# A change to a kernel

A Trainium2 kernel in Tile. Each change is traced through the code before it is run; then its result is given, and at the end why.

## The inputs

From the reference program:

~~~python
D_MODEL = 1024
BATCH = 1
SEQ = 512
DEPTH = 1
GRID_W = 64
HEAD_DIM = 64
N_Q_HEADS = 8
N_KV_HEADS = 2
Q_PER_KV = N_Q_HEADS // N_KV_HEADS
ATTN_WIDTH = N_Q_HEADS * HEAD_DIM
KV_WIDTH = N_KV_HEADS * HEAD_DIM
Q_BLOCK = 128
ROPE_THETA = 10000.0
AXIAL_DIM = HEAD_DIM // 2
SSD_D_INNER = D_MODEL
SSD_HEADDIM = 64
SSD_HEADS = SSD_D_INNER // SSD_HEADDIM
SSD_GROUPS = 2
SSD_HEADS_PER_GROUP = SSD_HEADS // SSD_GROUPS
SSD_STATE = 128
CONV_K = 5
CHUNK = 128
CONV_CH = SSD_D_INNER + 2 * SSD_GROUPS * SSD_STATE
N_BRANCH = 2
D_FF = ((8 * D_MODEL // 3 + 255) // 256) * 256
EPS = 1e-6
IN_SPLITS = (ATTN_WIDTH, KV_WIDTH, KV_WIDTH, SSD_D_INNER, CONV_CH, 2 * SSD_HEADS, N_BRANCH * D_MODEL)
D_IN_PROJ = sum(IN_SPLITS)
kernel_name = "hybrid_gqa_ssd_gated_sandwich_block"
_drawn_inputs = setup_inputs
def setup_inputs(seed: int = 0) -> dict:
    key = jax.random.key(seed)
    ks = jax.random.split(key, 24)
    L = DEPTH
    nrm = lambda k, shape, fan_in: jax.random.normal(k, shape, jnp.float32) * fan_in ** -0.5
    gain = lambda k, shape: 1.0 + 0.05 * jax.random.normal(k, shape, jnp.float32)
    dt0 = jnp.exp(jax.random.uniform(ks[6], (2, L, SSD_HEADS), jnp.float32, math.log(1e-3), math.log(1e-1)))
    dt_bias = dt0 + jnp.log(-jnp.expm1(-dt0))
    a_log = jnp.log(jax.random.uniform(ks[7], (2, L, SSD_HEADS), jnp.float32, 1.0, 16.0))
    return {
        "x": jax.random.normal(ks[0], (BATCH, SEQ, D_MODEL), jnp.float32),
        "w_in": nrm(ks[1], (L, D_MODEL, D_IN_PROJ), D_MODEL),
        "q_norm": gain(ks[2], (L, HEAD_DIM)),
        "k_norm": gain(ks[3], (L, HEAD_DIM)),
        "conv_w": nrm(ks[4], (L, CONV_K, CONV_CH), CONV_K),
        "conv_b": 0.02 * jax.random.normal(ks[5], (L, CONV_CH), jnp.float32),
        "dt_bias_f": dt_bias[0],
        "dt_bias_b": dt_bias[1],
        "a_log_f": a_log[0],
        "a_log_b": a_log[1],
        "d_skip": 1.0 + 0.1 * jax.random.normal(ks[8], (L, SSD_HEADS), jnp.float32),
        "ssd_norm": gain(ks[9], (L, SSD_D_INNER)),
        "w_attn_proj": nrm(ks[10], (L, ATTN_WIDTH, D_MODEL), ATTN_WIDTH),
        "w_ssd_proj": nrm(ks[11], (L, SSD_D_INNER, D_MODEL), SSD_D_INNER),
        "w_out": nrm(ks[12], (L, D_MODEL, D_MODEL), D_MODEL),
        "norm1_pre": gain(ks[13], (L, D_MODEL)),
        "norm1_post": gain(ks[14], (L, D_MODEL)),
        "norm2_pre": gain(ks[15], (L, D_MODEL)),
        "norm2_post": gain(ks[16], (L, D_MODEL)),
        "w_gate_up": nrm(ks[17], (L, D_MODEL, 2 * D_FF), D_MODEL),
        "w_down": nrm(ks[18], (L, D_FF, D_MODEL), D_FF),
    }
def setup_inputs(seed=0):
    import zlib
    import numpy as np
    out = dict(_drawn_inputs(seed))
    spreads = {}
    factors = {'q_norm': 8.0, 'k_norm': 8.0, 'conv_b': 2.845}
    for name, (base, spread) in spreads.items():
        noise = np.random.default_rng([zlib.crc32(name.encode()), seed]).standard_normal(out[name].shape)
        drawn = base * np.exp(spread * noise) if base else spread * noise
        out[name] = __import__('jax').numpy.asarray(drawn.astype(out[name].dtype))
    for name, factor in factors.items():
        out[name] = (out[name] * factor).astype(out[name].dtype)
    return out
~~~

## The kernel

This version passes the check below. Parts that the changes do not touch are left out, as marked.

~~~python
import numpy as np
from contextlib import ExitStack
from itertools import chain
import concourse.bass as bass
import concourse.tile as tile
from concourse import mybir
F32 = mybir.dt.float32
F32R = mybir.dt.float32r
BF16 = mybir.dt.bfloat16
I32 = mybir.dt.int32
U32 = mybir.dt.uint32
AF = mybir.ActivationFunctionType
ALU = mybir.AluOpType
AX = mybir.AxisListType
PSUM = bass.MemoryType.PSUM
DRAM = bass.MemoryType.DRAM
P = 128
D = 1024
S = 512
NT = S // P
KD = D // P
HD = 64
NQ = 8
NKV = 2
DFF = 2816
NF = DFF // P
EPS = 1e-6
NG = 2
XBH = 4
KVH = (0, 1, 3)
RBK = (5, 2)
RK = 5
XAT = (0, 0, 2, 4, 6, 8, 8, 8, 8)
WARM = 9
AHEAD = 2
C_TRIF, C_TRIB, C_ID, C_DEL, C_END = 0, 128, 256, 384, 392
R_DTB, R_AL, R_D, R_QK, R_END = 0, 32, 64, 80, 336
NPLAIN = 3
class Halves:
    def __init__(self, tiles):
        self.tiles = tiles
    def __getitem__(self, at):
        p, c = at
        i = c.start // 512
        return self.tiles[i][p, c.start - 512 * i : c.stop - 512 * i]
class Block:
    def __init__(self, ctx, tc, a, out):
        self.tc, self.nc, self.a, self.out = tc, tc.nc, a, out
        self.V, self.A, self.G, self.T = tc.nc.vector, tc.nc.scalar, tc.nc.gpsimd, tc.nc.tensor
        pool = lambda name, bufs, **kw: ctx.enter_context(tc.tile_pool(name=name, bufs=bufs, **kw))
        self.cp = pool("cp", 1)
        self.tp = pool("tp", 6)
        self.wp = pool("wp", 3)
        self.mp = pool("mp", 1)
        self.early = ExitStack()
        self.bp = self.early.enter_context(tc.tile_pool(name="bp", bufs=4))
        self.sp = self.early.enter_context(tc.tile_pool(name="sp", bufs=1))
        self.pp = pool("pp", 2, space=PSUM)
        self.dp = pool("dp", 1, space=DRAM)
        self.n = 0
        self.wseq, self.wraw, self.wready = self.weights(), [], []
    def nm(self, s):
        self.n += 1
        return f"{s}_{self.n}"
    SLOTS = {"x": 14, "z": 8, "q": 15, "t": 17, "e": 21}
    def slot(self, tag, shape, dt=F32, name="s"):
        pool = self.mp if tag == "t" else self.sp
        return pool.tile([P] + list(shape), dt, tag=tag, name=self.nm(name), bufs=self.SLOTS[tag])
    def const(self, shape, dt=F32, name="c"):
        n = self.nm(name)
        return self.cp.tile(list(shape), dt, tag=n, name=n)
    def tiny(self, n, name="t", dt=F32):
        return self.tp.tile([P, 16], dt, tag=name, name=self.nm(name))[:, :n]
    def ps(self, tag):
        return self.pp.tile([P, 512], F32, tag=tag, name=self.nm(tag))
    def load(self, dst, src):
        self.nc.sync.dma_start(dst, src)
    def weights(self):
        a = self.a
        for k0, kn in ((0, 3), (3, 3), (6, 2)):
            yield a["w_kv"][:, k0 : k0 + kn, :], kn * 288, "v" if k0 == 0 else "g"
        for j in range(12):
            yield a["w_xbc"][j], 1024, "g"
        for n in range(2):
            for i in range(4):
                yield a["w_z"][n, i], 1024, "g"
        for j in range(2 * KD):
            yield a["w_g"][j], 1024, "g"
        for j in range(KD):
            yield a["w_ap"][j], 512, "g"
        for j in range(KD):
            yield a["w_sp"][j], 1024, "g"
        for j in range(KD):
            yield a["w_o"][j], 1024, "gggggvvv"[j]
    def wload(self):
        c = next(self.wseq, None)
        if c is not None:
            src, n, lo = c
            raw = self.wp.tile([P, 1024], F32, tag="raw", name=self.nm("raw"))
            self.load(raw[:, :n], src)
            self.wraw.append((raw, n, lo))
    def wnext(self):
        while len(self.wready) <= AHEAD and self.presplit():
            pass
        return self.wready.pop(0)
    def presplit(self):
        if not self.wraw:
            self.wload()
        if not self.wraw:
            return False
        raw, n, lo = self.wraw.pop(0)
        e = self.V if lo == "v" else self.G
        h, l = (self.wp.tile([P, 1024], F32R, tag=s, name=self.nm(s), bufs=4) for s in ("whi", "wlo"))
        self.A.copy(h[:, :n], raw[:, :n])
        e.tensor_tensor(l[:, :n], raw[:, :n], h[:, :n].bitcast(F32), ALU.subtract)
        self.wready.append((h, l))
        return True
    def square_sum(self, dst, src, scale=1.0):
        j = self.tp.tile([P, 512], BF16, tag="junk", name=self.nm("junk"), bufs=1)
        self.A.activation(j, src, AF.Square, scale=scale, accum_out=dst)
    def row_rstd(self, ss, dst, sqrt=False):
        V = self.V
        s2 = ss.rearrange("p (t i) -> p t i", i=2)
        v = self.tiny(NT, "rv")
        V.tensor_tensor(v, s2[:, :, 0], s2[:, :, 1], ALU.add)
        V.tensor_scalar(v, v, 1.0 / D, EPS, ALU.mult, ALU.add)
        V.tensor_copy(dst, self.rsqrt(v, NT, sqrt))
        diag = self.slot("t", [NT, P], name="diag")
        for t in range(NT):
            V.tensor_scalar(diag[:, t], self.ident, dst[:, t : t + 1], None, ALU.mult)
        return diag.rearrange("p t s -> p (t s)")
    def spread(self, diag, bank, tag):
        p = self.ps(bank)
        self.T.matmul(p, self.ones, diag, start=True, stop=True)
        row = self.slot(tag, [S], name="row")
        self.A.copy(row, p)
        return row
    def mm3(self, o, lh, ll, rh, rl, first, last):
        self.T.matmul(o, ll, rh, start=first, stop=False)
        self.T.matmul(o, lh, rl, start=False, stop=False)
        self.last_mm = self.T.matmul(o, lh, rh, start=False, stop=last)
    def hilo(self, hi, lo, src):
        self.last_hi = self.A.copy(hi, src)
        self.V.tensor_tensor(lo, src, hi.bitcast(F32), ALU.subtract)
    def rsqrt(self, v, n, sqrt=False):
        V = self.V
        nv, y, t = (self.tiny(n, s) for s in ("rn", "ry", "rt"))
        V.tensor_scalar(nv, v, -0.5, None, ALU.mult)
        if sqrt:
            self.last_sqrt = self.A.activation(t, v, AF.Sqrt)
            V.reciprocal(y, t)
        return self.newton(v, nv, y, t, 1 if sqrt else 3)
    def newton(self, v, nv, y, t, steps):
        V = self.V
        if steps > 1:
            yi = y.bitcast(I32)
            V.tensor_scalar(yi, v.bitcast(I32), 1, None, ALU.arith_shift_right)
            V.tensor_scalar(yi, yi, -1, 0x5F3759DF, ALU.mult, ALU.add)
        for _ in range(steps):
            if v.shape[-1] == 1:
                V.tensor_scalar(t, y, y, nv, ALU.mult, ALU.mult)
            else:
                V.tensor_tensor(t, y, y, ALU.mult)
                V.tensor_tensor(t, t, nv, ALU.mult)
            V.scalar_tensor_tensor(y, t, 1.5, y, ALU.add, ALU.mult)
        return y
    def rms_cols(self, halves, sqrt=False, scale=1.0):
        V, A = self.V, self.A
        ss = self.tiny(2, "ss")
        for i, h in enumerate(halves):
            self.square_sum(ss[:, i : i + 1], h, scale)
            if i == 0:
                V.tensor_scalar(ss[:, 0:1], ss[:, 0:1], 1.0 / D, EPS, ALU.mult, ALU.add)
        v = self.tiny(1, "rv")
        V.tensor_scalar(v, ss[:, 1:2], 1.0 / D, ss[:, 0:1], ALU.mult, ALU.add)
        return self.rsqrt(v, 1, sqrt)
    def gain(self, name, tag):
        g = []
        for i in range(2):
            t = self.slot(tag, [512], name="gn")
            self.load(t, self.a[name][i * 512 : i * 512 + 512].partition_broadcast(P))
            g.append(t)
        return g
    def setup(self):
# ... lines 185 to 188 left out
        raws = [self.wp.tile([P, 1024], F32, tag="raw", name=self.nm("raw")) for _ in range(3)]
        raws.append(Halves([self.slot("q", [512], name="raw") for _ in range(2)]))
        wh, wl = ([self.wp.tile([P, 1024], F32R, tag=n, name=self.nm(n), bufs=4) for _ in range(4)] for n in ("whi", "wlo"))
        gcol = self.const([P, KD], name="gcol")
        self.cst = cst = self.const([P, C_END], name="cst")
        self.ident = cst[:, C_ID : C_ID + P]
        half = lambda w, k: w[k // 2][:, k % 2 * 512 : k % 2 * 512 + 512]
        for k in range(KD):
            xT.append(self.slot("t", [S], name="xT"))
            self.load(xT[k], a["xT"][k * P : k * P + P])
            if k == 0:
                self.load(gcol, a["norm1_pre"])
            self.load(half(raws, k), a["w_q"][k // 2, :, k % 2 * 512 : k % 2 * 512 + 512])
            if k == 4:
                self.load(self.ident, a["cst"][:, C_ID : C_ID + P])
            for t, i in xs[XAT[k] : XAT[k + 1]]:
                self.load(x[t][i], a["x"][t * P : t * P + P, i * 512 : i * 512 + 512])
        for _ in range(3):
# ... lines 207 to 211 left out
        with self.tc.manual_schedule(engines=engines):
            V.memset(self.ones, 1.0)
            A.activation(self.tiny(1, "rt"), self.ones[:, 0:1], AF.Sqrt)
            warm = self.ps("sa")
# ... lines 216 to 218 left out
            for k in range(KD):
                xh.append(self.slot("q", [S], F32R, "xh"))
                xl.append(self.slot("x", [S], F32R, "xl"))
                A.mul(xh[k], xT[k], gcol[:, k : k + 1])
                A.copy(half(wh, k), half(raws, k))
                V.scalar_tensor_tensor(xl[k], xT[k], gcol[:, k : k + 1], xh[k].bitcast(F32), ALU.mult, ALU.subtract)
                last = (V if k < 1 else G).tensor_tensor(half(wl, k), half(raws, k), half(wh, k).bitcast(F32), ALU.subtract)
                for t, i in xs[XAT[k] : XAT[k + 1]]:
                    self.square_sum(ss[:, 2 * t + i : 2 * t + i + 1], x[t][i])
                if k == RK:
                    diag = self.row_rstd(ss, self.rstd, sqrt=True)
            rb = self.ps("sa")
            for k in range(KD):
                for t in range(NT):
                    tok = slice(t * P, t * P + P)
                    self.mm3(pq[t], xh[k][:, tok], xl[k][:, tok], half(wh, k), half(wl, k), k == 0, k == KD - 1)
                    if (k, t) == RBK:
                        T.matmul(rb, self.ones, diag, start=True, stop=True)
        self.hT = [[self.bp.tile([P, 4, S], F32R, tag="b8", name=self.nm("hT")) for _ in range(2)] for _ in range(2)]
# ... lines 238 to 240 left out
        for k in range(KD):
# ... lines 242 to 244 left out
            with self.tc.issue_after(first.ins):
                for _ in range(KVH.count(k)):
                    self.presplit()
            if k == XBH:
                self.early_hi = self.last_hi
# ... lines 250 to 268 left out
    def hk(self, T2, k, sl=slice(0, S)):
        return T2[0][k // 4][:, k % 4, sl], T2[1][k // 4][:, k % 4, sl]
    def rope_tables(self):
        V = self.V
        tab = self.slot("t", [2, NT, HD], name="tab")
        self.load(tab, self.a["rope"])
        cos, sin = tab[:, 0], tab[:, 1]
        gq = self.rows[:, R_QK : R_QK + 256].rearrange("p (i d) -> p i d", i=4)
        self.rc = self.slot("t", [2, NT, HD], name="rc")
        self.rs = self.slot("t", [2, NT, HD], name="rs")
        for j, sc in ((0, HD ** -0.5), (1, 1.0)):
            for dst, tab, gi in ((self.rc, cos, 2 * j), (self.rs, sin, 2 * j + 1)):
                V.scalar_tensor_tensor(dst[:, j], tab, sc, gq[:, gi].unsqueeze(1).to_broadcast([P, NT, HD]), ALU.mult, ALU.mult)
        self.qT = []
        self.kT = [[self.slot("q", [S], F32R, "kT") for _ in range(2)] for _ in range(NKV)]
    def head_squares(self, src, i):
        sq = self.slot("t", [512], name="sq")
        self.A.activation(sq, src, AF.Square)
        self.V.tensor_reduce(self.hr[0][:, 8 * i : 8 * i + 8], self.hv(sq), AX.X, ALU.add)
    def head_rstd(self):
        ss, nv, y, t = self.hr
        self.V.tensor_scalar(ss, ss, 1.0 / HD, EPS, ALU.mult, ALU.add)
        self.V.tensor_scalar(nv, ss, -0.5, None, ALU.mult)
        self.newton(ss, nv, y, t, 3)
        self.hr = y
    def head_rope(self, src, cos, sin, nh):
        n = nh * HD
        h3 = lambda z: z.rearrange("p (h d) -> p h d", h=nh)
        v5 = lambda z: z.rearrange("p (h e b d) -> p h e b d", h=nh, e=2, b=2)
        b1, b2 = self.slot("t", [n], name="b1"), self.slot("t", [n], name="b2")
        for b in range(2):
            self.G.tensor_tensor(v5(b2)[:, :, :, b], v5(src)[:, :, :, 1 - b], sin(b), ALU.mult)
        self.V.tensor_tensor(h3(b1), h3(src), cos, ALU.mult)
        return b1, b2
    def head_norm(self, b1, b2, nh, r):
        h = b1.rearrange("p (h d) -> p h d", h=nh)
        self.V.tensor_tensor(b1, b1, b2, ALU.add)
        self.V.tensor_tensor(h, h, r.unsqueeze(2).to_broadcast([P, nh, HD]), ALU.mult)
        return h
    def trr(self, dst, src):
        self.T.transpose(dst.bitcast(F32R), src, self.identr)
    def qrope(self, q, t):
        tab = self.rs[:, 0, t].rearrange("p (e b d) -> p e b d", e=2, b=2)
        bb = self.head_rope(q, self.rc[:, 0, t].unsqueeze(1).to_broadcast([P, NQ, HD]),
                            lambda b: tab[:, :, b].unsqueeze(1).to_broadcast([P, NQ, 2, 16]), NQ)
        yield
        r = self.head_norm(*bb, NQ, self.hr[:, 8 * t : 8 * t + 8])
        for i in range(2):
            st = self.slot("t", [4, 2, HD], F32R, "stq")
            self.hilo(st[:, :, 0], st[:, :, 1], r[:, 4 * i : 4 * i + 4])
            self.stq[t].append(st)
        yield
    def q_transposed(self, h):
        p = self.ps("sb")
        for t in range(NT):
            self.trr(p[:, t * P : t * P + P], self.stq[t][h // 4][:, h % 4].rearrange("p e d -> p (e d)"))
        qT = self.slot("q", [S], F32R, "qT")
        (self.A.copy if h % 2 else self.V.tensor_copy)(qT, p)
        self.qT.append(qT)
    def kvproj(self):
        V, A, T, a = self.V, self.A, self.T, self.a
        w = []
        for k0, kn in ((0, 3), (3, 3), (6, 2)):
            with self.tc.issue_after(self.early_hi.ins):
                h, l = self.wnext()
            for k in range(kn):
                w.append((h[:, k * 288 : k * 288 + 288], l[:, k * 288 : k * 288 + 288]))
        self.vt = self.const([P, NT, NKV * HD], name="vt")
        self.dtr = self.const([P, NT, 32], name="dtr")
        kk = self.slot("t", [NT, NKV * HD], name="k")
        pks = [self.ps(tag) for tag in ("sb", "sb", "sa", "sa")]
        for k in range(KD):
            for t, pk in enumerate(pks):
                hh, hl = self.hk(self.hT, k, slice(t * P, t * P + P))
                self.mm3(pk[:, :288], hh, hl, *w[k], k == 0, k == KD - 1)
        for t, pk in enumerate(pks):
            A.copy(kk[:, t], pk[:, :128])
            A.copy(self.vt[:, t], pk[:, 128:256])
            V.tensor_tensor(self.dtr[:, t], pk[:, 256:288], self.rows[:, R_DTB : R_DTB + 32], ALU.add)
        return kk
    def krope(self, kk):
        V, A = self.V, self.A
# ... lines 351 to 353 left out
        s5 = sin.rearrange("p t g (e b d) -> p (t g) e b d", e=2, b=2)
        bb = self.head_rope(kk.rearrange("p t d -> p (t d)"), cos.rearrange("p t g d -> p (t g) d"),
                            lambda b: s5[:, :, :, b], NT * NKV)
        yield
        r = self.head_norm(*bb, NT * NKV, self.hr[:, 32:40])
        for half in range(2):
            st = [self.slot("t", [4, 2, HD], F32R, "stk") for _ in range(2)]
            src = r[:, 4 * half : 4 * half + 4].unsqueeze(2).to_broadcast([P, 4, 2, HD])
            A.copy(st[0], src)
            V.tensor_tensor(st[1], src, st[0].bitcast(F32), ALU.subtract)
            self.stk.append(st)
        yield
    def k_transposed(self, half):
        V, A = self.V, self.A
        for e in range(2):
            p = self.ps("sb")
            for i in range(4):
                self.trr(p[:, i * P : i * P + P], self.stk[half][e][:, i].rearrange("p e d -> p (e d)"))
            p4 = p.rearrange("p (t g s) -> p t g s", t=2, g=2)
            for g in range(NKV):
                dst = self.kT[g][e][:, half * 256 : half * 256 + 256].rearrange("p (t s) -> p t s", t=2)
                (A.copy if g else V.tensor_copy)(dst, p4[:, :, g])
    def decays(self):
        V, A, T = self.V, self.A, self.T
        new = lambda name: self.const([P, NT, 32], name=name)
        packs = []
        def tmp(name):
            i = len(packs) % 4
            if i == 0:
                packs.append(self.slot("t", [4, NT, 32], name="dk"))
            else:
                packs.append(packs[-1])
            return packs[-1][:, i]
        x = self.dtr
        ax, u, w, d, m, ln = (tmp(n) for n in ("ax", "u", "w", "d", "m", "ln"))
        V.tensor_single_scalar(ax, x, -1.0, ALU.mult)
        V.tensor_tensor(ax, ax, x, ALU.max)
        A.activation(u, ax, AF.Exp, scale=-1.0)
        V.tensor_single_scalar(w, u, 1.0, ALU.add)
        A.activation(ln, w, AF.Ln)
        V.tensor_single_scalar(d, w, 1.0, ALU.subtract)
        V.tensor_single_scalar(m, d, 0.0, ALU.is_equal)
        V.tensor_tensor(d, d, m, ALU.add)
        V.reciprocal(d, d)
        V.tensor_tensor(ln, ln, u, ALU.mult)
        V.tensor_tensor(ln, ln, d, ALU.mult)
        V.tensor_tensor(m, m, u, ALU.mult)
        V.tensor_tensor(ln, ln, m, ALU.add)
        self.dt = dt = new("dt")
        V.scalar_tensor_tensor(dt, x, 0.0, ln, ALU.max, ALU.add)
        ea = self.rows[:, R_AL : R_AL + 32]
        with self.tc.issue_after(self.last_silu.ins):
            A.activation(ea, ea, AF.Exp)
        v = tmp("v")
        V.tensor_single_scalar(v, dt, 1e-37, ALU.max)
        A.activation(v, v, AF.Ln)
        adt = tmp("adt")
        V.scalar_tensor_tensor(adt, dt, -1.0, ea.unsqueeze(1).to_broadcast([P, NT, 32]), ALU.mult, ALU.mult)
        af, ab = (z.rearrange("p (c h) -> p c h", c=NT) for z in (tmp("ab").rearrange("p c h -> p (c h)")[:, i : i + 64] for i in (0, 64)))
        V.tensor_copy(af, adt[:, :, 0:16])
        V.tensor_copy(ab, adt[:, :, 16:32])
        f2 = lambda z: z.rearrange("p c h -> p (c h)")
        yield
        p = self.ps("sc")
        T.matmul(p[:, 0:64], self.cst[:, C_TRIF : C_TRIF + P], f2(af), start=True, stop=True)
        T.matmul(p[:, 64:128], self.cst[:, C_TRIB : C_TRIB + P], f2(ab), start=True, stop=True)
        T.matmul(p[:, 128:256], self.ones, f2(adt), start=True, stop=True)
        fg, tot = tmp("fg"), tmp("tot")
        V.tensor_copy(fg[:, :, 0:16], p[:, 0:64].rearrange("p (c h) -> p c h", c=NT))
        V.tensor_copy(fg[:, :, 16:32], p[:, 64:128].rearrange("p (c h) -> p c h", c=NT))
        V.tensor_copy(f2(tot), p[:, 128:256])
        self.ecs, self.dec, self.wst = new("ecs"), new("dec"), new("wst")
        A.activation(self.ecs, fg, AF.Exp)
        A.activation(self.dec, tot, AF.Exp)
        V.tensor_tensor(tot, tot, fg, ALU.subtract)
        A.activation(self.wst, tot, AF.Exp)
        V.tensor_tensor(self.wst, self.wst, dt, ALU.mult)
        V.tensor_tensor(v, v, fg, ALU.subtract)
        stl = self.slot("t", [NT, 32, 4], F32R, "stl")
        str_ = self.slot("t", [NT, 32, 4], F32R, "str")
        one = self.ones.rearrange("p (a b) -> p a b", a=NT)
        for st, src, j, o in ((stl, v, 2, 0), (str_, fg, 0, 2)):
            V.tensor_copy(st[:, :, :, j], src)
            V.tensor_tensor(st[:, :, :, j + 1], src, st[:, :, :, j].bitcast(F32), ALU.subtract)
            V.tensor_copy(st[:, :, :, o], one)
            V.tensor_copy(st[:, :, :, o + 1], one)
        self.lT = self.const([P, NT, P], F32R, "lT")
        self.rT = self.const([P, NT, P], F32R, "rT")
        yield
        for st, dst in ((stl, self.lT), (str_, self.rT)):
            p = self.ps("sc")
            for c in range(NT):
                T.transpose(p[:, c * P : c * P + P].bitcast(F32R), st[:, c].rearrange("p r j -> p (r j)"), self.identr)
            A.copy(dst, p.rearrange("p (c s) -> p c s", c=NT))
        yield
    def xbc(self, qs, kk):
        V, A, T, a = self.V, self.A, self.T, self.a
        self.xs = [[self.slot("x", [512], name="xs") for _ in range(2)] for _ in range(NT)]
        self.Bt, self.BT, self.CT = [], [], []
        self.stk, self.stq = [], [[] for _ in range(NT)]
        def heads():
            self.head_squares(kk.rearrange("p t d -> p (t d)"), NT)
            self.head_rstd()
        k, q = self.krope(kk), [self.qrope(qs[t], t) for t in range(NT)]
        go = lambda g: lambda: next(g)
        tasks = {0: [heads], 1: [go(k)], 2: [go(k), go(q[0])], 3: [go(q[0]), go(q[1])], 4: [go(q[1]), go(q[2])],
                 5: [go(q[2]), go(q[3])], 6: [go(q[3])]}
        xt = lambda half, c: lambda: self.x_transposed(half, u, c)
        kt = lambda half: lambda: self.k_transposed(half)
        bt = lambda g: lambda: self.b_transposed(u[8 + g])
        qt = lambda h: lambda: self.q_transposed(h)
        inner = {4: ([kt(0)], [kt(1)]), 5: ([xt(0, 0), xt(0, 1)], [xt(0, 2), xt(0, 3)]), 7: ([], [qt(0)]), 8: ([qt(1)], [qt(2)]),
                 9: ([xt(1, 0), xt(1, 1)], [xt(1, 2), xt(1, 3)]), 10: ([bt(0), qt(3)], [qt(4), qt(5)]), 11: ([bt(1), qt(6)], [qt(7)])}
        u = []
        def silu():
            self.last_silu = A.activation(u[-1], u[-1], AF.Silu)
            if len(u) > 8:
                (self.BT if len(u) < 11 else self.CT).append(u[-1])
        engines = {getattr(mybir.EngineType, n) for n in ("PE", "Activation", "DVE", "Pool")}
        with self.tc.manual_schedule(engines=engines):
            for j in range(12):
                wh, wl = self.wnext()
                p = self.ps(("mm", "sc")[j // 2 % 2])
                first, second = inner.get(j, ([], []))
                self.chan_major(p, wh, wl, self.hT, ks=range(4), last=False)
                for f in first:
                    f()
                self.chan_major(p, wh, wl, self.hT, ks=range(4, KD), first=False)
                for f in second:
                    f()
                un = self.slot("z" if j < 8 else "x", [S], name="u")
                A.activation(un, p, AF.Identity, bias=self.cw[:, j, 5:6], scale=self.cw[:, j, 2:3])
                if u:
                    silu()
                u.append(un)
                for k, lo_o, n, lo_i in ((0, 2, S - 2, 0), (1, 1, S - 1, 0), (3, 0, S - 1, 1), (4, 0, S - 2, 2)):
                    V.scalar_tensor_tensor(un[:, lo_o : lo_o + n], p[:, lo_i : lo_i + n], self.cw[:, j, k : k + 1],
                                           un[:, lo_o : lo_o + n], ALU.mult, ALU.add)
                for f in tasks.get(j, ()):
                    f()
            silu()
    def x_transposed(self, half, u, c):
        p = self.ps("sa")
        for i in range(4):
            self.T.transpose(p[:, i * P : i * P + P], u[4 * half + i][:, c * P : c * P + P], self.ident)
        self.A.copy(self.xs[c][half], p)
    def b_transposed(self, u):
        p = self.ps("sa")
        for c in range(NT):
            self.T.transpose(p[:, c * P : c * P + P], u[:, c * P : c * P + P], self.ident)
        b = self.slot("x", [NT, P], name="Bt")
        self.A.copy(b, p.rearrange("p (c n) -> p c n", c=NT))
        self.Bt.append(b)
    def chan_major(self, p, wh, wl, hT, sl=slice(0, S), ks=range(KD), first=True, last=True):
        ks = list(ks)
        for k in ks:
            hh, hl = self.hk(hT, k, sl)
            c = slice(k * P, k * P + P)
            self.mm3(p[:, sl], wh[:, c], wl[:, c], hh, hl, first and k == ks[0], last and k == ks[-1])
    def zproj(self):
        self.z = [[None, None] for _ in range(NT)]
        for n in range(2):
            w = [self.wnext() for _ in range(4)]
            for t in range(NT):
                p = self.ps("mm")
                for k in range(KD):
                    hh, hl = self.hk(self.hT, k, slice(t * P, t * P + P))
                    wh, wl = w[k // 2]
                    c = slice((k % 2) * 512, (k % 2) * 512 + 512)
                    self.mm3(p, hh, hl, wh[:, c], wl[:, c], k == 0, k == KD - 1)
                z = self.slot("z", [512], name="z")
                self.A.copy(z, p)
                self.z[t][n] = z
                yield 5.2
    def softmax_rows(self, h):
        V, A, T = self.V, self.A, self.T
        g = h // (NQ // NKV)
        prs = []
        for t in range(NT):
            ps = self.ps("sa")
            q = self.qT[h][:, t * P : t * P + P]
            T.matmul(ps, q, self.kT[g][1], start=True, stop=False)
            self.last_score = T.matmul(ps, q, self.kT[g][0], start=False, stop=True)
            nmax = self.tiny(1, "nmax")
            V.tensor_reduce(nmax, ps, AX.X, ALU.max, negate=True)
            pr = self.slot("t", [512], name="pr")
            sm = self.tiny(1, "sm")
            self.last_exp = A.activation(pr, ps, AF.Exp, bias=nmax, accum_out=sm)
            rc = self.tiny(1, "rc")
            V.reciprocal(rc, sm)
            V.tensor_scalar(pr, pr, rc, None, ALU.mult)
            prs.append(pr)
        return prs
    def transpose_probs(self, prs):
        pt = []
        for k in range(NT):
            pp = self.ps("sb")
            for t in range(NT):
                self.T.transpose(pp[:, t * P : t * P + P], prs[t][:, k * P : k * P + P], self.ident)
            d = self.slot("t", [S], name="pt")
            (self.A.copy if k % 2 else self.V.tensor_copy)(d, pp)
            pt.append(d)
        return pt
    def attention(self, decays):
        self.aT = []
        prs, pts = {0: self.softmax_rows(0)}, {}
        for h in range(NQ):
            if h + 1 < NQ:
                prs[h + 1] = self.softmax_rows(h + 1)
            if h in (1, 3):
                with self.tc.issue_after(self.last_score.ins):
                    next(decays)
            yield 1.7
            pts[h] = self.transpose_probs(prs.pop(h))
            yield 1.8
            if h % 2:
                po = self.ps("sc")
                for k in range(NT):
                    for i in range(2):
                        g = (h - 1 + i) // (NQ // NKV)
                        self.T.matmul(po[i * HD : i * HD + HD, :], self.vt[:, k, g * HD : g * HD + HD], pts[h - 1 + i][k],
                                      start=k == 0, stop=k == NT - 1)
                hi, lo = self.slot("q", [S], F32R, "aTh"), self.slot("q", [S], F32R, "aTl")
                self.hilo(hi, lo, po)
                self.aT.append((hi, lo))
                yield 3.7
    def attn_proj(self):
        self.at = []
        for j in range(KD):
            wh, wl = self.wnext()
            p = self.ps("mm")
            for k in range(4):
                c = slice(k * P, k * P + P)
                self.mm3(p, wh[:, c], wl[:, c], *self.aT[k], k == 0, k == 3)
            at = self.slot("t", [S], name="at")
            self.A.copy(at, p)
            self.at.append(at)
    def spill(self, p):
        st = self.tp.tile([P, S], F32, tag="spill", name=self.nm("spill"), bufs=2)
        self.A.copy(st, p)
        n = self.nm("spd")
        d = self.dp.tile([P, S], F32, tag=n, name=n)
        self.load(d, st)
        return d
    def gates(self, js):
        for j in js:
            wh, wl = self.wnext()
            p = self.ps("mm")
            self.chan_major(p, wh, wl, self.hT)
            self.g_d[j] = self.spill(p)
            yield 5.2
    @staticmethod
    def hv(t):
        return t.rearrange("p (h d) -> p h d", h=8)
    def bch(self, t, c, d, g):
        return t[:, c, d * 16 + g * 8 : d * 16 + g * 8 + 8].unsqueeze(2).to_broadcast([P, 8, HD])
    def step(self, H, c, d, g):
        xw = self.slot("t", [512], name="xw")
        self.V.tensor_tensor(self.hv(xw), self.hv(self.xs[c][g]), self.bch(self.wst, c, d, g), ALU.mult)
        p = self.ps("sb")
        self.T.matmul(p, self.Bt[g][:, c], xw, start=True, stop=True)
        n = self.slot("t", [512], name="H")
        if H is None:
            self.A.copy(n, p)
        else:
            self.G.tensor_tensor(self.hv(n), self.hv(H), self.bch(self.dec, c, d, g), ALU.mult)
            self.V.tensor_tensor(n, n, p, ALU.add)
        return n
    def ssd_pre(self, c, g):
        V, A, T = self.V, self.A, self.T
        cc = slice(c * P, c * P + P)
        pcb = self.ps("sb")
# ... lines 626 to 635 left out
    def ssd_decay(self, c, g, b, cb):
        V, A, T = self.V, self.A, self.T
# ... lines 638 to 643 left out
        pf, pb = self.ps("sa"), self.ps("sa")
# ... lines 645 to 647 left out
        E = self.slot("t", [4, P], name="E")
# ... lines 649 to 653 left out
    def ssd_combine(self, c, g, yd, dcol, H):
        V, G, T = self.V, self.G, self.T
# ... lines 656 to 660 left out
            po = self.ps("sb")
# ... lines 662 to 668 left out
    def ssd(self):
        V, T = self.V, self.T
# ... lines 671 to 673 left out
        for c in range(NT - 1, 0, -1):
            for g in range(2):
                hb[c - 1][g] = self.step(hb[c][g], c, 1, g)
                yield 0.9
        hf = [None, None]
        units = [(c, g, b) for c in range(NT) for g in range(2) for b in range(2)]
        pre, E = {}, {}
        def ahead(i):
            if i < len(units):
                c, g, b = units[i]
                if b == 0:
                    pre[c, g] = self.ssd_pre(c, g)
                E[i] = self.ssd_decay(c, g, b, pre[c, g][0])
        ahead(0)
        for i, (c, g, b) in enumerate(units):
            ahead(i + 1)
            if b == 0:
                yd = self.ps("sc")
            for j in range(4):
                h = 4 * b + j
                T.matmul(yd[:, h * HD : h * HD + HD], E[i][:, j], self.xs[c][g][:, h * HD : h * HD + HD], start=True, stop=True)
            yield 1.6
            if b == 1:
                self.ssd_combine(c, g, yd, pre[c, g][1], (hf[g], hb[c][g]))
                yield 1.7
                if c < NT - 1:
                    hf[g] = self.step(hf[g], c, 0, g)
                    yield 0.9
                if g == 1:
                    for i2 in range(2):
                        self.square_sum(self.zss[:, 2 * c + i2 : 2 * c + i2 + 1], self.z[c][i2])
    def ssd_transposed(self):
        self.yT = [[self.bp.tile([P, 4, S], F32R, tag="b8", name=self.nm("yT")) for _ in range(2)] for _ in range(2)]
        for k in range(KD):
            p = self.ps(("sa", "sb")[k // 2 % 2])
            for c in range(NT):
                self.T.transpose(p[:, c * P : c * P + P], self.z[c][k // 4][:, (k % 4) * P : (k % 4) * P + P], self.ident)
            hi, lo = self.hk(self.yT, k)
            g = self.gssd[:, k : k + 1]
            self.A.mul(hi, p, g)
            self.V.scalar_tensor_tensor(lo, p, g, hi.bitcast(F32), ALU.mult, ALU.subtract)
    def y_rstd(self):
        diag = self.row_rstd(self.zss, self.rstd)
        self.ry = self.spread(diag, "sb", "t")
    def mix(self):
        V, A, G = self.V, self.A, self.G
        self.mT = []
        for j in range(KD):
            wh, wl = self.wnext()
            p = self.ps(("mm", "sc")[j % 2])
            self.chan_major(p, wh, wl, self.yT)
# ... lines 725 to 740 left out
    def banks8(self):
        return [[self.ps(tag) for _ in range(2)] for tag in ("sa", "sb", "mm", "sc")]
    def token_major8(self, nk, ntail, lhs, epilogue):
        po = self.banks8()
        w = []
        def one(k, t, n):
            hh, hl = lhs(k)
            wh, wl = w[k]
            tok, c = slice(t * P, t * P + P), slice(n * 512, n * 512 + 512)
            self.mm3(po[t][n], hh[:, tok], hl[:, tok], wh[:, c], wl[:, c], k == 0, k == nk - 1)
        for k in range(nk):
            w.append(self.wnext())
            if k < nk - ntail:
                for t in range(NT):
# ... lines 755 to 765 left out
    def out_proj(self):
        V, A, G, T = self.V, self.A, self.G, self.T
        self.h2T = [[self.sp.tile([P, 4, S], F32R, tag="h", name=self.nm("h2T"), bufs=4) for _ in range(2)] for _ in range(2)]
        half = lambda i, t: [x[i][:, :, t * 256 : t * 256 + 256] for x in self.h2T]
        self.blk = {"A11": half(0, 0), "A12": half(1, 0), "A22": half(1, 1)}
        for n in ("R1", "R2", "R3", "R4"):
            self.blk[n] = [self.sp.tile([P, 4, 256], F32R, tag="R", name=self.nm(n), bufs=8) for _ in range(2)]
# ... lines 773 to 777 left out
            ps = [self.ps(("sa", "sb", "mm", "sc")[t]) for _ in range(2)]
# ... lines 779 to 803 left out
        def epilogue(t, po):
# ... lines 805 to 814 left out
            d = self.dp.tile([P, D], F32, tag=n, name=n)
# ... lines 816 to 826 left out
    def product(self, dst, w, a, start):
        ah, al = self.blk[a]
        for k in range(4):
            c = slice(k * P, k * P + P)
            for i, (x, y) in enumerate(((w[1][:, c], ah), (w[0][:, c], al), (w[0][:, c], ah))):
                self.T.matmul(dst, x, y[:, k], start=start and k == 0 and i == 0, stop=k == 3 and i == 2, skip_group_check=True)
    def ffn(self, blocks2, blocks3, combine):
        V, A, G = self.V, self.A, self.G
        self.act = []
        def raws(j):
            raw = [self.wp.tile([P, 1024], F32, tag="raw", name=self.nm("raw")) for _ in range(2)]
            for i in range(2):
                self.load(raw[i], self.a["w_gu"][j, :, 2 * i : 2 * i + 2, :])
            return raw
        def prepare_plain(j):
            w = {}
            raw = raws(j)
            for n, (i, c) in {"B11": (0, 0), "B12": (0, 1), "B21": (1, 1), "B22": (1, 0)}.items():
                w[n] = hi, lo = [self.slot("t", [512], F32R, s) for s in ("ph", "pl")]
                A.copy(hi, raw[i][:, c * 512 : c * 512 + 512])
                V.tensor_tensor(lo, raw[i][:, c * 512 : c * 512 + 512], hi.bitcast(F32), ALU.subtract)
            return w
        def plainly(p, w, u, sl):
            for i in range(2):
                wh, wl = w[f"B{i + 1}{u + 1}"]
                for k in range(4):
                    c = slice(k * P, k * P + P)
                    self.mm3(p[:, sl], wh[:, c], wl[:, c], self.h2T[0][i][:, k, sl], self.h2T[1][i][:, k, sl],
                             i == 0 and k == 0, i == 1 and k == 3)
        def prepare(j):
            wgu = self.a["w_gu"][j]
            raw = self.wp.tile([P, 1024], F32, tag="raw", name=self.nm("raw"))
            b11 = self.slot("e", [512], name="b11")
            p13 = self.wp.tile([P, 1024], F32, tag="raw", name=self.nm("raw"))
# ... lines 861 to 866 left out
            def split(src, dst, lo):
                A.copy(dst[0], src)
                lo.tensor_tensor(dst[1], src, dst[0].bitcast(F32), ALU.subtract)
            w["B11"] = [self.slot("e", [512], F32R, "b11") for _ in range(2)]
            wide = [[self.wp.tile([P, 1024], F32R, tag=s, name=self.nm(s), bufs=4) for s in ("whi", "wlo")] for _ in range(3)]
# ... lines 872 to 883 left out
        def activate(j, up, sign, g):
            V.tensor_tensor(g, g, rb, ALU.mult)
            A.activation(g, g, AF.Silu)
            act = self.slot("t" if j < self.SLOTS["t"] else "e", [S], name="act")
            V.scalar_tensor_tensor(act, up, sign, g, ALU.mult, ALU.mult)
            self.act.append(act)
        def finish(j, w, u, x7, pw, g):
            self.product(u[:, :256], w["P1"], "R1", False)
            up = self.slot("e", [512], name="up")
            A.copy(up[:, :256], pw[:, :256])
            V.tensor_tensor(up[:, :256], up[:, :256], u[:, :256], ALU.add)
            V.tensor_tensor(up[:, 256:], x7, u[:, :256], ALU.add)
            activate(j, up, -1.0, g)
# ... lines 897 to 899 left out
            ps = [self.ps("sa" if j == 0 else "sb") for _ in range(2)]
# ... lines 901 to 919 left out
                ps = [self.ps("sa") for _ in range(2)]
# ... lines 921 to 924 left out
            A.activation(g, g, AF.Silu)
            act = self.slot("t", [S], name="act")
            V.tensor_tensor(act, g, ps[1], ALU.mult)
            self.act.append(act)
        for j in range(NPLAIN, NF):
            with self.tc.issue_after(last_hi.ins):
                w = prepare(j)
            v, u = self.ps("sb"), self.ps("sa")
            self.product(v[:, :256], w["B21"], "A12", True)
            self.product(u[:, :256], w["B11"], "A11", True)
            if late:
                finish(*late)
            g = self.slot("e", [512], name="g")
            A.copy(g[:, :256], v[:, :256])
            V.tensor_tensor(g[:, :256], g[:, :256], u[:, :256], ALU.add)
            px, pw = self.ps("sc"), self.ps("mm")
            self.product(px[:, :256], w["P3"], "R3", True)
            x7 = self.slot("e", [256], name="x7")
            A.copy(x7, px[:, :256])
            self.product(pw[:, :256], w["B22"], "R4", True)
            self.product(u[:, :256], w["P2"], "R2", False)
            self.product(px[:, :256], w["P4"], "A22", False)
            A.copy(g[:, 256:], px[:, :256])
            V.tensor_tensor(g[:, 256:], g[:, 256:], u[:, :256], ALU.add)
            late = (j, w, u, x7, pw, g)
        finish(*late)
    def down(self):
        V, A = self.V, self.A
        g = self.gain("norm2_post", "e")
        self.wseq = ((self.a["w_dn"][j], 1024, "v") for j in range(NF))
        split = {}
        def lhs(k):
            for i in range(k // 2 * 2, min(k // 2 * 2 + 4, NF), 2):
                if i not in split:
                    split[i] = hi, lo = [self.sp.tile([P, 2, S], F32R, tag="R", name=self.nm(n), bufs=8) for n in ("ach", "acl")]
                    for e in range(2):
                        A.copy(hi[:, e], self.act[i + e])
                        V.tensor_tensor(lo[:, e], self.act[i + e], hi[:, e].bitcast(F32), ALU.subtract)
            return [h[:, k % 2] for h in split[k // 2 * 2]]
        def epilogue(t, po):
            x = [self.slot("e", [512], name="x2") for _ in range(2)]
            for i in range(2):
                self.load(x[i], self.x2_d[t][:, i * 512 : i * 512 + 512])
            m = [self.slot("e", [512], name="o") for _ in range(2)]
            r2 = self.rstd[:, t : t + 1]
            r = self.rms_cols(po, sqrt=True, scale=r2)
            V.tensor_tensor(r, r, r2, ALU.mult)
            for i in range(2):
                V.tensor_tensor(m[i], po[i], g[i], ALU.mult)
            for i in range(2):
                V.scalar_tensor_tensor(m[i], m[i], r, x[i], ALU.mult, ALU.add)
                self.load(self.out[t * P : t * P + P, i * 512 : i * 512 + 512], m[i])
        self.token_major8(NF, 4, lhs, epilogue)
    @staticmethod
    def weave(main, main_us, fill, fill_us):
        done = at = 0.0
        for us in main:
            at += us
            while done / fill_us < at / main_us:
                n = next(fill, None)
                if n is None:
                    break
                done += n
        for _ in fill:
            pass
    def run(self):
        qs = self.setup()
        self.rope_tables()
        self.xbc(qs, self.kvproj())
        self.g_d = [None] * (2 * KD)
        fill = chain(self.zproj(), self.gates(range(NG)))
        decays = self.decays()
        next(decays)
        self.weave(self.attention(decays), 46.0, fill, 5.2 * (8 + NG))
        with self.tc.issue_after(self.last_exp.ins):
            for z in self.z:
                for i in range(2):
                    self.A.activation(z[i], z[i], AF.Silu)
        self.weave(self.ssd(), 41.0, self.gates(range(NG, 2 * KD)), 5.2 * (2 * KD - NG))
        self.ssd_transposed()
        self.attn_proj()
        self.mix()
        self.early.close()
        with self.tc.tile_pool(name="lp", bufs=1, reuse_waits="tile") as self.sp:
            self.feed_forward()
    def feed_forward(self):
        with self.tc.manual_schedule(engines={mybir.EngineType.PE}):
            self.ffn(*self.out_proj())
        self.down()
def shape_constants():
    i = np.arange(P)
    c = np.zeros((P, C_END), np.float32)
    c[:, C_TRIF : C_TRIF + P] = i[:, None] <= i[None, :]
    c[:, C_TRIB : C_TRIB + P] = i[:, None] >= i[None, :]
    c[:, C_ID : C_ID + P] = i[:, None] == i[None, :]
    c[:, C_DEL : C_DEL + 8] = ((i[:, None] % 64) // 4) % 8 == np.arange(8)[None, :]
    return c
def rope_tables():
    f = np.float32
    half = HD // 2
    inv = f(10000.0) ** (-np.arange(0, half, 2, dtype=f) / f(half))
    tok = np.arange(S)
    ang = [(tok // 64).astype(f)[:, None] * inv[None], (tok % 64).astype(f)[:, None] * inv[None]]
    cos = np.concatenate([np.cos(ang[0])] * 2 + [np.cos(ang[1])] * 2, 1)
    sin = np.concatenate([-np.sin(ang[0]), np.sin(ang[0]), -np.sin(ang[1]), np.sin(ang[1])], 1)
    lay = lambda tab: tab.reshape(NT, P, HD).transpose(1, 0, 2)
    return np.stack([lay(cos), lay(sin)], 1).astype(f)
def lay_out(inputs):
    g = {n: np.asarray(v)[0] for n, v in inputs.items()}
    w = g["w_in"]
    q, kv, z, xbc, dt, gt = (w[:, s] for s in (slice(0, 512), slice(512, 768), slice(768, 1792), slice(1792, 3328),
                                               slice(3328, 3360), slice(3360, 5408)))
    def rows(m, n, kk):
        K, N = m.shape
        return m.reshape(K // (P * kk), kk, P, N // n, n).transpose(3, 0, 2, 1, 4).reshape(N // n, K // (P * kk), P, kk * n)
    def pairs(m):
        gt, up = m[:NF], m[NF:]
        return np.stack([gt[..., :512], up[..., :512], up[..., 512:], gt[..., 512:]], 2)
    swap = np.arange(HD).reshape(2, 2, 16)[:, ::-1].reshape(HD)
    r = [g["dt_bias_f"], g["dt_bias_b"], g["a_log_f"], g["a_log_b"], g["d_skip"],
         g["q_norm"], g["q_norm"][swap], g["k_norm"], g["k_norm"][swap]]
    conv = np.concatenate([g["conv_w"], g["conv_b"][None]], 0)
    o = {
        "x": g["x"],
        "cst": shape_constants(),
        "rope": rope_tables(),
        "rows": np.concatenate(r),
        "conv": conv.reshape(6, 12, P).transpose(2, 1, 0),
        "w_q": rows(q, 512, 2)[0],
        "w_kv": np.concatenate([kv, dt], 1).reshape(KD, P, 288).transpose(1, 0, 2),
        "w_xbc": rows(xbc, P, KD)[:, 0],
        "w_z": rows(z, 512, 2),
        "w_g": rows(gt, P, KD)[:, 0],
        "w_ap": rows(g["w_attn_proj"], P, 4)[:, 0],
        "w_sp": rows(g["w_ssd_proj"], P, KD)[:, 0],
        "w_o": g["w_out"].reshape(KD, P, D),
        "w_gu": pairs(rows(g["w_gate_up"], P, KD)[:, 0]),
        "w_dn": g["w_down"].reshape(NF, P, D),
    }
    o["xT"] = g["x"].T
    for n in ("norm1_pre", "ssd_norm"):
        o[n] = g[n].reshape(KD, P).T
# ... lines 1067 to 1069 left out
def kernel(**inputs):
# ... lines 1071 to 1074 left out
    for n, v in lay_out(inputs).items():
        arrays[f"in_{n}"] = v
        a[n] = nc.dram_tensor(f"in_{n}", v.shape, mybir.dt.from_np(v.dtype), kind="ExternalInput").ap()
    out = nc.dram_tensor("out_0", (S, D), F32, kind="ExternalOutput").ap()
# ... lines 1079 to 1083 left out
~~~

## The check

Each version is built for the chip and then run in the instruction-level simulator with its race detector on. The run must end, and the outputs must be finite and agree with the reference within bounds. A version can fail by a data race, a semaphore race, a deadlock, NaN or inf, wrong values, a read of memory that it has not written, or a refusal by the build. The simulator fills memory that was never written with NaN and refuses most reads of bytes that still belong to an earlier tile. Tile gives a tile its slot at its first write; tiles of one tag take their slots in the order in which the code first writes them, while other ready work may be reordered; a deadlock over slots is found when the kernel is built.

## Change 1, to the kernel above

~~~diff
--- before.py
+++ after.py
@@ -446,7 +446,7 @@
                 T.transpose(p[:, c * P : c * P + P].bitcast(F32R), st[:, c].rearrange("p r j -> p (r j)"), self.identr)
             A.copy(dst, p.rearrange("p (c s) -> p c s", c=NT))
         yield
-    def xbc(self, qs, kk):
+    def xbc(self, qs, kk, z):
         V, A, T, a = self.V, self.A, self.T, self.a
         self.xs = [[self.slot("x", [512], name="xs") for _ in range(2)] for _ in range(NT)]
         self.Bt, self.BT, self.CT = [], [], []
@@ -462,8 +462,9 @@
         kt = lambda half: lambda: self.k_transposed(half)
         bt = lambda g: lambda: self.b_transposed(u[8 + g])
         qt = lambda h: lambda: self.q_transposed(h)
-        inner = {4: ([kt(0)], [kt(1)]), 5: ([xt(0, 0), xt(0, 1)], [xt(0, 2), xt(0, 3)]), 7: ([], [qt(0)]), 8: ([qt(1)], [qt(2)]),
-                 9: ([xt(1, 0), xt(1, 1)], [xt(1, 2), xt(1, 3)]), 10: ([bt(0), qt(3)], [qt(4), qt(5)]), 11: ([bt(1), qt(6)], [qt(7)])}
+        inner = {5: ([], [kt(0)]), 6: ([kt(1)], [xt(0, 0), xt(0, 1)]), 7: ([xt(0, 2), xt(0, 3)], []), 9: ([qt(0)], [qt(1)]),
+                 10: ([xt(1, 0), xt(1, 1)], [xt(1, 2), xt(1, 3)]), 11: ([qt(2), qt(3)], [bt(0)]),
+                 12: ([qt(4), qt(5)], [bt(1)]), 13: ([qt(6), qt(7)], [])}
         u = []
         def silu():
             self.last_silu = A.activation(u[-1], u[-1], AF.Silu)
@@ -492,6 +493,11 @@
                 for f in tasks.get(j, ()):
                     f()
             silu()
+            for j in (12, 13):
+                for half in inner[j]:
+                    next(z)
+                    for f in half:
+                        f()
     def x_transposed(self, half, u, c):
         p = self.ps("sa")
         for i in range(4):
@@ -521,10 +527,12 @@
                     wh, wl = w[k // 2]
                     c = slice((k % 2) * 512, (k % 2) * 512 + 512)
                     self.mm3(p, hh, hl, wh[:, c], wl[:, c], k == 0, k == KD - 1)
+                    if k == 3:
+                        yield 2.6
                 z = self.slot("z", [512], name="z")
                 self.A.copy(z, p)
                 self.z[t][n] = z
-                yield 5.2
+                yield 2.6
     def softmax_rows(self, h):
         V, A, T = self.V, self.A, self.T
         g = h // (NQ // NKV)
@@ -990,12 +998,13 @@
     def run(self):
         qs = self.setup()
         self.rope_tables()
-        self.xbc(qs, self.kvproj())
+        z = self.zproj()
+        self.xbc(qs, self.kvproj(), z)
         self.g_d = [None] * (2 * KD)
-        fill = chain(self.zproj(), self.gates(range(NG)))
+        fill = chain(z, self.gates(range(NG)))
         decays = self.decays()
         next(decays)
-        self.weave(self.attention(decays), 46.0, fill, 5.2 * (8 + NG))
+        self.weave(self.attention(decays), 46.0, fill, 5.2 * (6 + NG))
         with self.tc.issue_after(self.last_exp.ins):
             for z in self.z:
                 for i in range(2):
~~~

### Trace

1. Hunks in diff order.
- `xbc` gains parameter `z`, a generator.
- `inner` is rescheduled: `kt` to j=5/6, `xt(0,·)` to 6/7, `qt` to 9, 11, 12, 13, `xt(1,·)` to 10, `bt` to 11/12. This touches banks "sa"/"sb" and tags "x", "q", "t".
- After the last `silu()`, a loop over j=12,13 calls `next(z)` four times inside the `manual_schedule` block. This touches bank tag "mm", tags "whi"/"wlo"/"raw", and slot tag "z".
- `zproj` yields 2.6 after k=3 and 2.6 at the end.
- `run` creates `z = self.zproj()`, passes it on, chains it, and uses 6+NG in the weave.

2. New names. `zproj` is a generator, so its body first runs at the first `next(z)`. `self.hT` exists by then. `for z in self.z` later rebinds the local `z`, but `chain` holds the generator object already. Four calls consume two halves of t=0 and two of t=1, so six tiles remain out of eight, which agrees with `6 + NG`. `weave` drains `fill`, so all of `self.z` is filled before the Silu loop. Nothing is missing here.

3. Are the moved transposes fed in time? At j, `silu()` acts on u[j-1] after both inner lists.
- `xt(0,0)` at j=6 reads u[0..3]. The last, u[3], had its Silu at j=4.
- `xt(1,·)` at j=10 reads u[4..7]; u[7] had its Silu at j=8.
- `bt(0)` at j=11 reads u[8], Silu at j=9. `bt(1)` at 12 reads u[9], Silu at j=10.
- `kt(0)` at j=5 follows both `go(k)` steps of j=1,2. `qt(0)` at j=9 reads `stq` for all four t, and the last was written in tasks[6].

Every producer stands earlier in the code, so the reads are ordered.

4. Does tag "x" (14) hold? Eight `xs`, u[8..11] and two `Bt` make 14, with `xl` finished in setup. Tag "q" (15): kT 4 plus qT 8 make 12, with xh dead. Tag "t" at j=5: rc, rs, one remaining stk pair, six stq and two b tiles make about 12, plus whatever `qs` and other tiles allocated in left-out lines occupy. `kt(0)` comes before tasks[5], so its stk pair is released earlier in code than the new writes. These sums raise nothing.

5. Do the halves of a z accumulation survive the interleaving? With `yield 2.6` after k=3, `qt(4)`, `qt(5)` write "sb" banks while the z group is open in an "mm" bank. The Trainium skill's PSUM page has `first_mm` clear only the bank containing the output, so the open group in another bank keeps its bits. For slot tag "z", the first z tile needs u[0]'s slot, whose last readers are the transposes of j=6,7, earlier in code. That suspicion closes.

6. What does the first `next(z)` emit? `w = [self.wnext() for _ in range(4)]`, with `while len(self.wready) <= AHEAD and self.presplit()`. Count the splits. Setup makes the three kv splits (`KVH` has three entries). In kvproj the first `wnext` adds none, the second splits xbc0 and the third xbc1. From then on each call splits the chunk two ahead. At j=10 chunk Z0 (`w_z[0,0]`) is split, and at j=11 chunk Z1. The four calls in `zproj` then split:
- call 1: Z2, returns Z0
- call 2: Z3, returns Z1
- call 3: Z4 (`w_z[1,0]`), returns Z2
- call 4: Z5, returns Z3

7. Slots for those splits: "whi" and "wlo" have `bufs=4`. Z0, Z1, Z2, Z3 fill all four. The xbc10 and xbc11 tiles they follow were last read in matmuls already emitted, so those writes can proceed. Z4's `self.A.copy(h[:, :n], raw[:, :n])` needs a fifth slot, the first to be freed among Z0..Z3. Who reads Z0? `wh, wl = w[k // 2]` at k=0,1 for every t from 0 to 3. The other three chunks are likewise read up to t=3. So Z4's copy cannot start until matmuls of t=3 have run.

8. Can t=3 run first? `p = self.ps("mm")` has two banks (`pp` bufs 2). t=0 takes one, t=1 the other, once the j=8,9 users are evacuated. t=2 needs t=0's bank, released by `self.A.copy(z, p)` for t=0. That copy is emitted in the second `next(z)`, after Z4's and Z5's `A.copy`, on the same ScalarE.

9. May ScalarE take `A.copy(z, p)` before Z4's copy? Before the change `zproj` ran in the weave, outside any manual block on that engine, where other ready work may overtake the waiting split. Now `next(z)` stands in the `with self.tc.manual_schedule(engines=engines)` block, if the added indentation is followed: `for j in (12, 13)` lines up with `silu()`, inside the `with`. The set names "PE", "Activation", "DVE", "Pool", so ScalarE's instructions keep code order. The Trainium skill's TensorE page also calls the ScalarE queue strict FIFO, so an instruction waiting at its head holds back those behind it.

10. The cycle: Z4's ScalarE copy waits for the release of a "whi" slot, hence for the t=3 matmuls. t=3 comes after t=2, and t=2 waits for an "mm" bank. That bank waits for the t=0 `A.copy(z, p)`, which stands behind Z4's copy on ScalarE. The t=2 and t=3 matmuls are additionally traced only after the manual block, in attention's weave. Nothing else frees a "whi" slot.

11. Did the older manual section have the same shape? For xbc at j, the split of xbc[j+2] reuses the slot of xbc[j-2], whose matmuls are already emitted. One chunk is held there against four here, so lookahead two fits in four slots. With four held and two ahead, six tiles compete for four slots.

12. Weighing. Operands, engines and bank uses of the other moves are unremarkable, and no unordered access appeared. The slot cycle of step 10 follows from printed lines and does not depend on timing. Its only assumption is that `manual_schedule` keeps ScalarE's code order, which its hand-placed contents suggest. The forecast is a deadlock over slots, found when the kernel is built.

Verdict before the run: it deadlocks (chance of passing: 5 in 100).

### Result

The version deadlocked.

~~~text
DeadlockException: Deadlock detected!
Tile whi_248_1242 (needed by I-1244, InstTensorCopy from kernel.py::114) is waiting for a slot of tag 'whi' of pool 'wp' (bufs=4); all of that tag's slots are held by whi_222_1108, whi_231_1170, whi_242_1230, whi_245_1236.
Tile raw_385_1699 (needed by I-1700, InstDMACopy from kernel.py::77) is waiting for a slot of tag 'raw' of pool 'wp' (bufs=3); all of that tag's slots are held by raw_247_1240, raw_250_1246, raw_382_1693.
Tile sb_264_1320 (needed by I-1321, InstMatmult from kernel.py::309) is waiting for a slot of tag 'sb' of pool 'pp' (bufs=2); all of that tag's slots are held by sb_256_1272, sb_262_1313.
Tile mm_311_1454 (needed by I-1455, InstMatmult from kernel.py::139) is waiting for a slot of tag 'mm' of pool 'pp' (bufs=2); all of that tag's slots are held by mm_253_1252, mm_261_1300.
Tile sa_326_1520 (needed by I-1521, InstMatmult from kernel.py::543) is waiting for a slot of tag 'sa' of pool 'pp' (bufs=2); all of that tag's slots are held by sa_259_1293, sa_321_1509.
If the tiles on a line above must be live at the same time, raise bufs= for their tag or give some of them another tag.
  line 1088, in kernel: with tile.TileContext(nc) as tc, ExitStack() as ctx:
~~~

## Trying a fix

Step 10's cycle: `whi_248_1242` is Z4, and holders `whi_222_1108`, `whi_231_1170`, `whi_242_1230`, `whi_245_1236` are Z0 to Z3. The repair must limit lookahead in `zproj`'s group of four, so Z4 is split only after the t=3 matmuls are traced.

~~~diff
--- before.py
+++ after.py
@@ -100,6 +100,6 @@
             self.load(raw[:, :n], src)
             self.wraw.append((raw, n, lo))
-    def wnext(self):
-        while len(self.wready) <= AHEAD and self.presplit():
+    def wnext(self, ahead=AHEAD):
+        while len(self.wready) <= ahead and self.presplit():
             pass
         return self.wready.pop(0)
@@ -520,5 +520,5 @@
         self.z = [[None, None] for _ in range(NT)]
         for n in range(2):
-            w = [self.wnext() for _ in range(4)]
+            w = [self.wnext(min(AHEAD, 3 - i)) for i in range(4)]
             for t in range(NT):
                 p = self.ps("mm")
~~~

Limits 2, 2, 1, 0 split Z2 and Z3, then nothing, leaving `wready` empty. Z4 to Z7 are split in the weave, after every reader of Z0 to Z3 is traced; the gates refill likewise. Inside the manual block, t=0 and t=1 take the two "mm" banks, and their z tiles reuse transposed u slots. The remaining risk is a tag "t" or bank conflict from the moved transposes that the first deadlock hid; counts from printed lines stay within 17, assuming `qs` holds four. Chance of passing: 88 in 100.

The patched version passed the check.

The run confirms that the build completes and every check passes with limits 2, 2, 1, 0; it does not test the forecast's "t" count, whose four `qs` tiles are a guess at left-out lines, and the version was not run on a chip. The patch cures the cycle and keeps all four `next(z)` calls. Limiting the lookahead is one repair, not the only possible one: six slots each for "whi" and "wlo", if they fit in SBUF, would also hold Z0 to Z5 at once; that was not tried. It gives up splitting Z4 and Z5, and later the first two gate chunks, ahead of a group's matmuls.

## Why change 1 failed

In a manual section, a slot that an instruction waits for must be freed by work that neither stands behind it on an engine kept in order nor waits for something that does. The cycle here follows from the "Activation" entry in the engine set, from `bufs=4` and from the two "mm" banks. Before the change the same four `wnext` calls ran in `weave`, outside that block, where the copies out of the "mm" banks could pass the waiting split.

On a chip. The build stops while the instructions are being ordered, so no program exists and nothing reaches a chip.

The trace in hindsight. The forecast was right. Steps 6 to 10 decided it, and they hold. Step 9 leans on the assumption that `manual_schedule` keeps code order on ScalarE, which step 12 admits; the deadlock and the patched version's pass both agree with it. The strict FIFO cited beside it concerns the running engine, not the builder's ordering. Step 4 left `qs` uncounted because its lines are left out, and the patched version built with that tag unchanged.

To carry over. When a generator that collects several prefetched tiles is moved into a `manual_schedule` block, add the tiles held to those prefetched ahead and compare the sum with `bufs`. If it is larger, check whether the copy that frees the next resource stands behind the waiting prefetch on the same engine.
